# A change to a kernel

A Trainium2 kernel in raw Bass. Each change is traced through the code before it is run; then its result is given, and at the end why.

## The inputs

From the reference program:

~~~python
D_MODEL = 1024
BATCH = 1
SEQ = 512
DEPTH = 1
MIX_WIDTH = D_MODEL // 2
DN_HEADS = 4
DN_DIM = MIX_WIDTH // DN_HEADS
DN_CONV = 5
CHUNK = 64
POOL_WINDOWS = (2, 4, 8, 16)
POOL_GROUPS = 4
POOL_DIM = MIX_WIDTH // POOL_GROUPS
ML_HEADS = 4
ML_V_DIM = MIX_WIDTH // ML_HEADS
ML_QK_DIM = ML_V_DIM // 2
N_BRANCH = 3
N_EXPERTS = 32
N_GROUPS = 8
EXPERTS_PER_GROUP = N_EXPERTS // N_GROUPS
TOP_K = 2
D_EXPERT = D_MODEL // 2
MOE_BLOCK = 128
LN_EPS = 1e-5
NORM_EPS = 1e-6
SPLITS = (3 * MIX_WIDTH,
          MIX_WIDTH,
          2 * DN_HEADS,
          2 * DN_HEADS,
          MIX_WIDTH,
          ML_HEADS * ML_QK_DIM,
          ML_HEADS * ML_QK_DIM,
          MIX_WIDTH,
          MIX_WIDTH,
          2 * ML_HEADS,
          2 * ML_HEADS,
          N_BRANCH * D_MODEL)
D_IN_PROJ = sum(SPLITS)
kernel_name = 'hybrid_gdn_pool_mlstm_grouped_moe_encoder'
~~~

The reference program's inputs, by name, type and shape:

~~~text
x: float32 [1, 512, 1024]
ln_in_g: float32 [1024]
ln_in_b: float32 [1024]
w_in: float32 [1, 1024, 7200]
dn_conv_w: float32 [1, 5, 1536]
dn_a_log: float32 [1, 8]
dn_dt_bias: float32 [1, 8]
dn_norm_w: float32 [1, 512]
pool_w: float32 [1, 4, 128, 128]
pool_scale: float32 [1, 512]
ml_gate_b: float32 [1, 16]
ml_norm_w: float32 [1, 512]
w_branch: float32 [1, 3, 512, 1024]
w_out: float32 [1, 1024, 1024]
ln_mix_g: float32 [1, 1024]
ln_mix_b: float32 [1, 1024]
router_w: float32 [1024, 32]
router_b: float32 [32]
moe_w1: float32 [1, 32, 1024, 512]
moe_w3: float32 [1, 32, 1024, 512]
moe_w2: float32 [1, 32, 512, 1024]
ln_ffn_g: float32 [1, 1024]
ln_ffn_b: float32 [1, 1024]
~~~

## The kernel

This version passes the check below. Parts that the changes do not touch are left out, as marked.

~~~python
import concourse.bass as bass
from concourse import mybir
from concourse.alu_op_type import AluOpType as ALU
from contextlib import ExitStack
import numpy as np
F32 = mybir.dt.float32
F32R = mybir.dt.float32r
I32 = mybir.dt.int32
ACT = mybir.ActivationFunctionType
AX = mybir.AxisListType
P = 128
SEQ, DM = 512, 1024
NT = SEQ // P
KT = DM // P
# ... lines 15 to 25 left out
WC = KT * FE
HALF = WC // 2
NRAW, NSPLIT = 12, 3
# ... lines 29 to 39 left out
    upto, after = (j <= i), (j >= i)
# ... lines 41 to 57 left out
        half = win // 2
# ... lines 59 to 69 left out
PRODUCTS = ((0, 0), (0, 1), (1, 0))
class Chain:
    def __init__(self, eng, sem):
        self.eng, self.sem, self.n, self.base = eng, sem, 0, 0
# ... lines 74 to 89 left out
def hybrid_encoder(nc, x, ln_in_g, ln_in_b, w_in, pool_w, w_branch, w_out, ln_mix_g, ln_mix_b,
                   moe_w1, moe_w3, moe_w2, ln_ffn_g, ln_ffn_b, const, small, out):
    root = ExitStack()
    stages = [[]]
    def sem(name):
        stages[-1].append(nc.alloc_semaphore(name))
        return stages[-1][-1]
# ... lines 97 to 114 left out
    with root:
        def sb(stack, name, shape, dt=F32, side=None):
            return stack.enter_context(nc.sbuf_tensor(name, shape, dt, side=side))
# ... lines 118 to 127 left out
        mixer = ExitStack()
        yT = sb(mixer, "yT", [P, 3, NH, SEQ])
        inputs = ExitStack()
        h_part = [sb(inputs, f"h_part{i}", [P, KT, SEQ], F32R) for i in range(2)]
        attention = ExitStack()
        qkT = sb(attention, "qkT", [P, 2, NH, SEQ])
        kTok = sb(attention, "kTok", [P, NT, NH, DV])
        vTok = sb(attention, "vTok", [P, NT, NH, DV])
        beta = sb(attention, "beta", [P, NT, 8])
        cum = sb(attention, "cum", [P, NT, 24])
        gg = sb(attention, "gg", [P, NT, 24])
        mstack = ExitStack()
        mk = sb(mstack, "mk", [P, 2, SEQ])
        mq = sb(mstack, "mq", [P, NH, SEQ])
        mvx = sb(mstack, "mvx", [P, NT, NH, DV + 1])
        mrow = sb(mstack, "mrow", [P, 2, SEQ])
        acol = sb(mstack, "acol", [P, NT, 8])
        emx = sb(mstack, "emx", [P, NT, 8])
        rooms = h2[:, :, :].rearrange("p a b -> p (a b)")
        gw = [rooms[:, KT * P * i:KT * P * (i + 1)].rearrange("p (k n) -> p k n", k=KT) for i in range(2)]
        bw = [rooms[:, 2 * KT * P + NH * P * i:2 * KT * P + NH * P * (i + 1)].rearrange("p (k n) -> p k n", k=NH) for i in range(2)]
        w_rows = w_in.rearrange("(p k) n -> p k n", k=KT)
        front(nc, sem, sb, pb, cn, locals())
        next_stage()
        mlstm(nc, sem, sb, pb, cn, locals())
        next_stage()
        mstack.close()
        deltanet(nc, sem, sb, pb, cn, locals())
# ... lines 156 to 161 stand in the diff
                   norm_ready, gmul_ready, g, ln_in, lag):
    for step in range(NT + lag):
        t = step
        if t < NT:
            x_ready(t)
            for half in range(2):
                chain.add(dve.bn_stats(stats[:, t, half, :], src[:, t, 512 * half:512 * half + 512]))
            chain.wait()
            dve.bn_aggr(mv[:, t, :], stats[:, t, :, :]).then_inc(stats_ready, 1)
            dve.wait_ge(std_ready, t + 1)
            chain.link(dve.reciprocal(rstd[:, t:t + 1], rstd[:, t:t + 1]))
            dve.wait_ge(stats_ready, t + 1)
            dve.tensor_scalar(nmr[:, t:t + 1], mv[:, t, 0:1], rstd[:, t:t + 1], -1.0, ALU.mult, ALU.mult).then_inc(scale_ready, 1)
        t = step - lag
        if t >= 0:
            if t == 0:
                dve.wait_ge(ln_in, 32)
            dve.wait_ge(norm_ready, t + 1)
            dve.tensor_tensor(src[:, t, :], src[:, t, :], g, ALU.mult).then_inc(gmul_ready, 1)
def layer_norm_act(act, src, mv, rstd, nmr, eps, stats_ready, std_ready, scale_ready, norm_ready, between=None):
    for t in range(NT):
        if between is not None:
            between(t)
        act.wait_ge(stats_ready, t + 1)
        act.activation(rstd[:, t:t + 1], mv[:, t, 1:2], ACT.Sqrt, bias=eps).then_inc(std_ready, 1)
        act.wait_ge(scale_ready, t + 1)
        act.activation(src[:, t, :], src[:, t, :], ACT.Identity, scale=rstd[:, t:t + 1],
                       bias=nmr[:, t:t + 1]).then_inc(norm_ready, 1)
def front(nc, sem, sb, pb, cn, v):
# ... lines 191 to 196 left out
    st = ExitStack()
    with st:
# ... lines 199 to 211 left out
        sp = sb(st, "sp", [P, 3, NT, 16])
# ... lines 213 to 261 left out
        with nc.Block() as block:
# ... lines 263 to 284 left out
            def _(pe):
# ... lines 286 to 295 left out
                def chunk(c, between=None):
# ... lines 297 to 299 left out
                    for m in range(2):
                        if n >= 3:
                            pe.wait_ge(proj_copied, n - 2)
                        if C_MV <= starts[c] < C_MV + MW:
                            for half in range(2):
                                t = 2 * m + half
                                for k in range(KT):
                                    for a, b in PRODUCTS:
# ... lines 308 to 310 left out
                        else:
                            for k in range(KT):
                                for a, b in PRODUCTS:
# ... lines 314 to 324 left out
                for k in range(KT):
                    for a, b in PRODUCTS:
# ... lines 327 to 340 left out
                for d, tri in enumerate((cn("upto"), cn("after"))):
                    a, b = slice(4 * d, 4 * d + 4), slice(8 + 4 * d, 12 + 4 * d)
# ... lines 343 to 390 left out
            def _(act):
                act.wait_ge(eps_set, 1)
                def copy_turned(t):
                    for half in range(2):
                        act.wait_ge(turned, 2 * t + half + 1)
                        act.activation(h_part[0][:, 4 * half:4 * half + 4, t * P:(t + 1) * P],
                                       gate_banks[2 * t + half][:, :].rearrange("p (k s) -> p k s", k=4), ACT.Copy).then_inc(turn_copied, 1)
                def high(c):
# ... lines 399 to 403 left out
                    act.activation(w_part[c % 2][0], raw_room(c), ACT.Copy).then_inc(w_high, 1)
# ... lines 405 to 413 left out
                act.activation(ws_part[0], sml[:, SM_W:SM_W + KT * 32].rearrange("p (k n) -> p k n", k=KT), ACT.Copy).then_inc(ws_high, 1)
                def token_gates():
                    act.wait_ge(small_proj, 1)
                    act.activation(ab[:, :, :], gps[:, 0:128].rearrange("p (t n) -> p t n", t=NT), ACT.Copy).then_inc(small_copied, 1)
# ... lines 418 to 426 left out
                def gates(n):
                    if n == 4:
                        act.wait_ge(rows_proj, 1)
                        act.activation(nrm[0:32, 0, :], rps[0][0:32, :], ACT.Copy).then_inc(rows_copied, 1)
# ... lines 431 to 433 left out
                def copy_qkv(n):
# ... lines 435 to 437 left out
                    act.activation(raw[:, n % 3, 2:2 + SEQ], pj[n % 3][:, :], ACT.Copy).then_inc(proj_copied, 1)
# ... lines 439 to 453 left out
                for n in range(12, 16):
                    ahead(n)
                    act.wait_ge(proj_done, n + 1)
                    if n < 14:
                        act.wait_ge(rows_zero, 2)
                        for half in range(2):
                            rows = slice(QK * half, QK * half + QK)
                            last = act.activation(mq[rows, 2 * (n - 12) + half, :], pj[n % 3][rows, :], ACT.Copy)
                    else:
                        last = act.activation(mk[:, n - 14, :], pj[n % 3][:, :], ACT.Copy, scale=QK ** -0.5)
# ... lines 464 to 475 left out
                def token_copy(m):
                    act.wait_ge(tok_turned, m + 1)
                    dst = (kTok if m < 4 else vTok)[:, m % 4, :, :]
                    act.activation(dst, tp[m % 2][:, :].rearrange("p (h e) -> p h e", h=NH), ACT.Copy).then_inc(tok_copied, 1)
                square(0)
                for n in range(16, 20):
# ... lines 482 to 485 left out
                    for half in range(2):
                        last = act.activation(mvx[:, tiles + half, heads:heads + 2, 0:DV], src[:, half], ACT.Copy)
# ... lines 488 to 490 left out
                for n in range(20, 24):
# ... lines 492 to 495 left out
                    act.activation(up[:, 8:8 + SEQ], pj[n % 3][:, :], ACT.Copy).then_inc(proj_copied, 1)
# ... lines 497 to 507 left out
                for n in range(28, 32):
# ... lines 509 to 513 left out
                    act.activation(yT[:, 1, g, :], rps[g % 2][:, :], ACT.Copy,
                                   scale=sml[:, SM_NORM + 4 + g:SM_NORM + 5 + g]).then_inc(pool_done, 1)
            @block.vector
            def _(dve):
# ... lines 518 to 529 left out
                def low(c):
# ... lines 531 to 533 left out
                    dve.tensor_tensor(w_part[c % 2][1], raw_room(c), w_part[c % 2][0].bitcast(F32), ALU.subtract).then_inc(w_low_dve, 1)
                for n in range(2 * NT):
# ... lines 536 to 538 left out
                    at = (slice(None), slice(4 * half, 4 * half + 4), slice(t * P, (t + 1) * P))
                    dve.wait_ge(turn_copied, n + 1)
                    dve.tensor_tensor(h_part[1][at], gate_banks[n][:, :].rearrange("p (k s) -> p k s", k=4),
                                      h_part[0][at].bitcast(F32), ALU.subtract).then_inc(turn_low, 1)
                low(1)
                dve.wait_ge(ws_high, 1)
                dve.tensor_tensor(ws_part[1], sml[:, SM_W:SM_W + KT * 32].rearrange("p (k n) -> p k n", k=KT),
                                  ws_part[0].bitcast(F32), ALU.subtract).then_inc(ws_low, 1)
                def gates():
# ... lines 548 to 564 left out
                    dve.tensor_tensor(gg[:, :, 8:16], sp[:, 2, :, 8:16], sp[:, 1, :, 8:16], ALU.subtract).then_inc(gates_done, 1)
# ... lines 566 to 568 left out
                    for t in range(1, NT):
                        u = NT - 1 - t
                        first = dve.tensor_tensor(others[:, t, 0:4], others[:, t - 1, 0:4], gg[:, t - 1, 8:12], ALU.add)
                        second = dve.tensor_tensor(others[:, u, 4:8], others[:, u + 1, 4:8], gg[:, u + 1, 12:16], ALU.add)
                        if t < NT - 1:
                            chain.add(first)
                            chain.link(second)
                        else:
                            first.then_inc(gates_done, 1)
                            second.then_inc(gates_done, 1)
# ... lines 579 to 597 left out
                dve.tensor_tensor(acol[:, :, :], gg[:, :, 16:24], cum[:, :, 16:24], ALU.subtract).then_inc(a_done, 1)
# ... lines 599 to 622 left out
            def _(pool):
# ... lines 624 to 633 left out
                for c in POOL_LOW:
                    pool.wait_ge(proj_done, 2 * (c - 1))
                    pool.wait_ge(w_high, c + 1)
                    pool.tensor_tensor(w_part[c % 2][1], raw_room(c), w_part[c % 2][0].bitcast(F32), ALU.subtract).then_inc(w_low_pool, 1)
# ... lines 638 to 640 left out
                for g in range(4):
# ... lines 642 to 655 left out
                    pool.tensor_tensor(yT[:, 1, g, :], w, up[:, 8:8 + SEQ], ALU.subtract).then_inc(pooled, 1)
                    pool.wait_ge(pooled, g + 1)
def mlstm(nc, sem, sb, pb, cn, v):
    sml, epsc, yT, mq, mvx, mrow, acol, emx = (v[k] for k in ("sml", "epsc", "yT", "mq", "mvx", "mrow", "acol", "emx"))
    ident = v["ident"]
    st = ExitStack()
    with st:
# ... lines 663 to 680 left out
        with nc.Block() as block:
# ... lines 682 to 736 left out
            def _(act):
                def copy_scores(h):
                    if h >= 2:
                        act.wait_ge(weighted, 2 * (h - 1))
                    for j in range(NT):
                        n = 4 * h + j
                        act.wait_ge(score_done, n + 1)
                        act.activation(scores[:, h % 2, j, :], qb[n % 2][:, :], ACT.Copy).then_inc(score_copied, 1)
# ... lines 745 to 779 left out
            def _(dve):
# ... lines 781 to 828 left out
                def norm(h):
                    for t in range(NT):
                        g = h * NT + t
                        o = hs[:, t, h, :]
                        dve.tensor_scalar(o, o, mv[:, g, 0:1], rstd[:, g:g + 1], ALU.subtract, ALU.mult).then_inc(mnormed, 1)
# ... lines 834 to 846 left out
def deltanet(nc, sem, sb, pb, cn, v):
# ... lines 848 to 850 left out
    st = ExitStack()
    NB = 2 * NT
    BATCH = [(m % 2, m // 2 if m % 2 == 0 else NT - 1 - m // 2) for m in range(NB)]
    with st:
# ... lines 855 to 930 left out
        def tile(t):
            return slice(t * P, (t + 1) * P)
        def heads(ap):
            return ap[:, :].rearrange("p (h e) -> p h e", h=NH)
        def halves(ap, l, side):
            return ap.rearrange("p h (n s b) -> p h n s b", s=2, b=LEVELS[l])[:, :, :, side, :]
# ... lines 937 to 942 left out
        with nc.Block() as block:
# ... lines 944 to 981 left out
            def _(pe):
                pe.wait_ge(s_zero, 2)
                for op in order:
                    if op[0] == "fill":
                        what, c, r, k = op[1:]
                        if what == "gate":
# ... lines 988 to 992 left out
                            for a, b in PRODUCTS:
# ... lines 994 to 1104 left out
            def _(act):
                act.wait_ge(eg_arg, 1)
                act.activation(eg[:, :, :, :], eg[:, :, :, :], ACT.Exp).then_inc(eg_ready, 1)
                def high(g):
# ... lines 1109 to 1113 left out
                    act.activation(gw_part[g % 2][0], gw[g % 2], ACT.Copy).then_inc(gw_high, 1)
                high(0)
                high(1)
                for op in order:
# ... lines 1118 to 1144 left out
                    elif kind == "turn":
                        act.wait_ge(turn_done, m + 1)
                        act.activation(tn[:, m % 4, :, :], heads(pr[1]), ACT.Copy).then_inc(tn_copied, 1)
                    elif kind == "again":
                        l = op[2]
                        act.wait_ge(again_done, at_again(m, l) + 1)
                        act.activation(halves(tn[:, m % 4, :, :], l, d), halves(heads(lv[d]), l, d), ACT.Copy).then_inc(again_copied, 1)
                    elif kind == "y1":
                        act.wait_ge(y1_done, at_level(m, op[2]) + 1)
                        act.wait_ge(y1_cleared, at_level(m, op[2]) + 1)
                        act.activation(halves(y1s[:, d, :, :], op[2], d), packed(lv[d], 0, op[2]),
                                       ACT.Copy).then_inc(y1_copied, 1)
                    elif kind == "write" and m < NB // 2:
                        act.wait_ge(o_done, m + 1)
                        act.activation(oT[:, :, tile(t)], heads(sc[m % 2]), ACT.Copy).then_inc(o_taken, 1)
# ... lines 1160 to 1171 left out
            def _(dve):
# ... lines 1173 to 1176 left out
                chain.add(dve.tensor_tensor(eg[:, :, 1, :], cum[:, :, 8:16], cum[:, :, 0:8], ALU.subtract))
                chain.wait()
                dve.tensor_copy(eg[:, :, 2, :], cum[:, :, 8:16]).then_inc(eg_arg, 1)
                def low(g):
# ... lines 1181 to 1185 left out
                    dve.tensor_tensor(gw_part[g % 2][1], gw[g % 2], gw_part[g % 2][0].bitcast(F32), ALU.subtract).then_inc(gw_low, 1)
                low(0)
                low(1)
                for op in order:
# ... lines 1190 to 1210 left out
                    col = slice(4 * d, 4 * d + 4)
                    if kind == "gram":
# ... lines 1213 to 1216 left out
                        chain.link(dve.tensor_tensor(dd, heads(pr[0]), bc(cum[:, t, col], 2, P), ALU.subtract))
# ... lines 1218 to 1235 left out
                    elif kind == "p2":
# ... lines 1237 to 1239 left out
                        dve.tensor_tensor(old, old, packed(lv[d], 1, l), ALU.subtract).then_inc(t_updated, 1)
                    elif kind == "read":
# ... lines 1242 to 1245 left out
                        dve.tensor_tensor(r, vTok[:, t, :, :], r, ALU.subtract).then_inc(r_ready, 1)
# ... lines 1247 to 1289 left out
                        pool.tensor_tensor(ot[:, i % 2, :, :], mt[:, m % 4, :, :], bc(cn(f"level{d}_{LEVELS[l]}"), 1, NH),
                                           ALU.mult).then_inc(ot_ready, 1)
def weight_units(count):
    units = []
    for e in range(count + 1):
        if e < count:
            units += [("w1", e, 0), ("w1", e, 1), ("w3", e, 0), ("w3", e, 1)]
        if e >= 1:
            units += [("w2", e - 1, 0), ("w2", e - 1, 1)]
    return units
def carve(room, *sizes):
    views, at = [], 0
    for n in sizes:
        views.append(room[:, at:at + n])
        at += n
    return views
def back(nc, sem, sb, pb, cn, v):
    w_in, w_branch, w_out = v["w_in"], v["w_branch"], v["w_out"]
    cst, sml, epsc, yT, h2 = (v[k] for k in ("cst", "sml", "epsc", "yT", "h2"))
    ident, ones = v["ident"], v["ones"]
    raw = v["wraw"]
    dram = {name: v["moe_" + name].rearrange("e (p k) n -> e p (k n)", p=P) for name in ("w1", "w3", "w2")}
    FT = FE // P
    TE = NT * NE
    st = ExitStack()
    with st:
        with ExitStack() as first:
            hT = sb(first, "h2T", [P, KT, SEQ])
            small_a = sb(first, "small_a", [P, HALF])
# ... lines 1319 to 1324 stand in the diff
        xg = sb(st, "xg", [SLOTS, 2, DM])
        xs = sb(st, "xs", [P, 2, KT, 2, SLOTS], F32R)
        hc = sb(st, "hc", [P, 2, FE])
        s1, sl, s3, act_t = (sb(st, n, [P, FT, SLOTS]) for n in ("s1", "sl", "s3", "act_t"))
        ys = sb(st, "ys", [SLOTS, 2, DM])
        rows_all = sb(st, "rows_all", [SLOTS, 2, NE + OVER], I32)
        flag = sb(st, "flag", [1, 1 + OVER], I32)
        gate_tok = sb(st, "gate_tok", [P, 2, NT])
        stats, mv, rstd = sb(st, "stats2", [P, NT, 2, 6]), sb(st, "mv2", [P, NT, 2]), sb(st, "rstd2", [P, NT])
        onek = sb(st, "onek", [P, 2, NT, NE])
        wo = raw[:, 8:12, :].rearrange("p (r a) (b n) -> p r (a b) n", r=2, n=512)
        merged = raw[:, 6:8, :].rearrange("p a (b n) -> p (a b) n", n=SEQ)
        free_at = COFF["upto"][0]
        lng, lnb = cst[:, free_at:free_at + DM], cst[:, free_at + DM:free_at + 2 * DM]
        sco, posk, sk = carve(cst[:, free_at + 2 * DM:], TE, 2 * NT, 4 * NT)
        sco, sk = sco.rearrange("p (t e) -> p t e", t=NT), sk.rearrange("p (a t) -> p a t", a=4)
        gf, bf, scratch = lng, lnb, cst[:, free_at:free_at + 2 * DM]
        sel, rank, mask, earlier, m23, table, place_one = carve(
            small_a, TE, TE, TE, 5 * NE, NE, 2 * NT * 2 * NE, 2 * NT * SLOTS)
        gw_col, bw_col = carve(place_one, KT * NE, KT * NE)
        lgt, pk, hi, lo, g3, gm, gts, sums, gcol, bcol, bias = carve(
            small_b, TE, 2 * TE, 2 * NT * NG, 2 * NT * NG, 3 * NT * NG, 2 * NT, 6 * NT * NG, 2 * NE, KT, KT, NE)
        tok = lambda ap: ap.rearrange("p (t e) -> p t e", t=NT)
        sel, rank, mask, lgt = tok(sel), tok(rank), tok(mask), tok(lgt)
        earlier = earlier.rearrange("p (t e) -> p t e", t=NT + 1)
        table = table.rearrange("p (i c e) -> p i c e", c=2, e=NE)
        place_one = place_one.rearrange("p (i s) -> p i s", s=SLOTS)
        pk = pk.rearrange("p (i e) -> p i e", e=NE)
        hi, lo = (r.rearrange("p (g a) -> p g a", a=2) for r in (hi, lo))
# ... lines 1354 to 1375 left out
        cp = pb(st, "cp")
        yp, gp, lp = [hb[0], hb[1], yb[0]], gb, tx
        AT_ROWS = TE + NE
        AT_SPARE = AT_ROWS + 2 * NE
        AT_SUMS = AT_SPARE + 2 * OVER
        class Count:
            def __init__(self, sem, base=0):
                self.sem, self.base = sem, base
        class Signals:
            def __init__(self, first=None):
                units = len(weight_units(NE))
                self.by_name = {}
                def put(name, total):
                    self.by_name[name] = Count(sem("moe_" + name)) if first is None else Count(first.by_name[name].sem, total)
                    return self.by_name[name]
                self.w_in = [put(f"w_in{i}", 16 * (units // NRAW)) for i in range(NRAW)]
                self.gathered = [put(f"gathered{i}", 8 * NE) for i in range(2)]
                self.scattered = [put(f"scattered{i}", 8 * NE) for i in range(2)]
                self.hi_done, self.lo_done, self.split_used = (put(n, 4 * NE) for n in ("hi_done", "lo_done", "split_used"))
                self.w2_used, self.y_ready = put("w2_used", 2 * NE), put("y_ready", 2 * NE)
                (self.x_turned, self.xhi_done, self.xlo_done, self.h1_copied, self.h3_copied, self.h1_turned, self.h3_turned,
                 self.h1_summed, self.h3_summed, self.silu_done, self.act_done) = (put(n, NE) for n in (
                     "x_turned", "xhi_done", "xlo_done", "h1_copied", "h3_copied", "h1_turned", "h3_turned",
                     "h1_summed", "h3_summed", "silu_done", "act_done"))
        assert len(weight_units(NE)) % NRAW == 0
        S = Signals()
        S2 = Signals(S)
        kept_in, wo_in, h_in = [sem(f"kept_in{i}") for i in range(KT // 2)], [sem(f"wo_in{i}") for i in range(2)], [sem(f"h_in{i}") for i in range(NT)]
# ... lines 1404 to 1409 stand in the diff
            sem(n) for n in ("mg_turned", "mg_turn_copied", "mg_logits", "mg_logit_set", "mg_scores"))
        mask_done, earlier_done, pos_done = sem("mg_mask"), sem("mg_earlier"), sem("mg_pos")
        table_done, place_done, rows_summed, rows_done = (sem("mg_" + n) for n in ("table", "place", "rows_summed", "rows"))
        spare_done, spare_summed, over_ready = sem("mg_spare"), sem("mg_spare_summed"), sem("mg_over_ready")
        zeroed = sem("moe_zeroed")
        y_in = [sem(f"y_in{t}") for t in range(NT)]
        lnf_in, out_stored = sem("ln3_in"), sem("out_done")
        fstats_ready, fstd_ready, o_ready = (sem(f"ln3_{n}") for n in ("stats", "std", "o"))
        dve_chain = sem("back_dve_chain")
        def wait(eng, count, value):
            if value > 0:
                eng.wait_ge(count.sem, count.base + value)
        def place_of(units, which, e, half):
            q = units.index((which, e, half))
            return q % NRAW, 16 * (q // NRAW + 1)
        def split_unit(e, which, half):
            return 4 * e + (0 if which == "w1" else 2) + half
        def first_weights(sp, places):
            for q in places:
                which, e, half = weight_units(NE)[q]
                sp.dma_start(raw[:, q, :], dram[which][e][:, half * HALF:(half + 1) * HALF]).then_inc(S.w_in[q].sem, 16)
        def sync_program(sp, S, count, expert, begun, between=None):
            units = weight_units(count)
            for q, (which, e, half) in enumerate(units):
                if q < begun:
                    continue
                if q >= NRAW:
                    before, eb, hb_ = units[q - NRAW]
# ... lines 1438 to 1441 left out
                sp.dma_start(raw[:, q % NRAW, :], expert(sp, dram[which], e)[:, half * HALF:(half + 1) * HALF])\
# ... lines 1443 to 1466 left out
        def tensor_program(pe, S, count, between=None):
# ... lines 1468 to 1474 left out
            def first_products(e, which, half):
# ... lines 1476 to 1484 left out
                for kk in range(4):
                    lhs = xs[:, e % 2, 4 * half + kk, :, :].rearrange("p a s -> p (a s)")
                    cols = slice(kk * FE, (kk + 1) * FE)
                    pe.matmul(bank[:, :], lhs, whi[:, u % NSPLIT, cols], start=(half == 0 and kk == 0), stop=False)
                    last = pe.matmul(bank[:, :], lhs, wlo[:, u % NSPLIT, cols], start=False, stop=(half == 1 and kk == 3))
# ... lines 1490 to 1502 left out
            def second_products(e, half):
# ... lines 1504 to 1508 left out
                for kk in range(2):
                    k = 2 * half + kk
                    for c in range(2):
                        cols = slice(kk * DM + c * 512, kk * DM + c * 512 + 512)
# ... lines 1513 to 1533 left out
        def scalar_program(act, S, count):
            units = weight_units(count)
            def high(u):
# ... lines 1537 to 1540 left out
                wait(act, S.split_used, u + 1 - NSPLIT)
                act.activation(whi[:, u % NSPLIT, :], raw[:, room, :], ACT.Copy).then_inc(S.hi_done.sem, 1)
            def x_high(e):
                wait(act, S.x_turned, e + 1)
                wait(act, S.split_used, 4 * (e - 1))
                act.activation(xs[:, e % 2, :, 0, :], tx[:, :].rearrange("p (k s) -> p k s", k=KT), ACT.Copy).then_inc(S.xhi_done.sem, 1)
            def copy_h1(e):
                wait(act, S.split_used, 4 * e + 2)
                wait(act, S.h1_turned, e)
                act.activation(hc[:, 0, :], hb[0][:, :], ACT.Copy).then_inc(S.h1_copied.sem, 1)
            def copy_h3(e):
                wait(act, S.split_used, 4 * e + 4)
                wait(act, S.h3_turned, e)
                act.activation(hc[:, 1, :], hb[1][:, :], ACT.Copy).then_inc(S.h3_copied.sem, 1)
# ... lines 1555 to 1558 left out
            def take_y(e):
                wait(act, S.w2_used, 2 * e + 2)
                wait(act, S.scattered[e % 2], 16 * (e // 2))
                for c in range(2):
                    act.activation(ys[:, e % 2, c * 512:c * 512 + 512], yb[c][0:SLOTS, :], ACT.Copy).then_inc(S.y_ready.sem, 1)
# ... lines 1564 to 1581 left out
        def vector_program(dve, S, count, begun=0, between=None):
            units = weight_units(count)
            def low(u):
# ... lines 1585 to 1588 left out
                dve.tensor_tensor(wlo[:, u % NSPLIT, :], raw[:, room, :], whi[:, u % NSPLIT, :].bitcast(F32), ALU.subtract).then_inc(S.lo_done.sem, 1)
            def x_low(e):
                wait(dve, S.xhi_done, e + 1)
                dve.tensor_tensor(xs[:, e % 2, :, 1, :], tx[:, :].rearrange("p (k s) -> p k s", k=KT),
                                  xs[:, e % 2, :, 0, :].bitcast(F32), ALU.subtract).then_inc(S.xlo_done.sem, 1)
# ... lines 1594 to 1607 left out
            x_low(0)
            for e in range(count + 1):
                if e >= 1:
                    product(e - 1)
                low(4 * e + 2)
                low(4 * e + 3)
                low(4 * e + 4)
                if e + 1 < count:
                    x_low(e + 1)
                if e < count:
                    sum_h1(e)
                low(4 * e + 5)
                if between is not None:
                    between(e)
        def blocks_left(eng):
            eng.wait_ge(over_ready, 1)
            return eng.value_load(flag[0:1, 0:1], min_val=0, max_val=OVER)
        def further(eng, w, e):
            ex = eng.value_load(flag[0:1, e + 1:e + 2], min_val=0, max_val=NE - 1)
            return w[bass.ds(ex, 1)].rearrange("o p n -> (o p) n")
        with nc.Block() as block:
            @block.sync
            def _(sp):
                for row, col in ((v["ln_mix_g"], gcol), (v["ln_mix_b"], bcol)):
                    sp.dma_start(col, row.rearrange("o (p k) -> (o p) k", k=KT)).then_inc(col_in, 16)
                for c in range(KT):
                    sp.dma_start(sig[:, c, :], v["kept_dram"][0, c]).then_inc(kept_in[c // 2], 16)
                    sp.dma_start(merged[:, c, :], v["kept_dram"][1, c]).then_inc(kept_in[c // 2], 16)
                for half in range(2):
# ... lines 1637 to 1650 stand in the diff
                def between(q):
                    if q == 6 * 8:
                        sp.wait_ge(over_ready, 1)
                        sp.dma_start(gf, v["ln_ffn_g"].to_broadcast([P, DM])).then_inc(lnf_in, 16)
                        sp.dma_start(bf, v["ln_ffn_b"].to_broadcast([P, DM])).then_inc(lnf_in, 16)
                sync_program(sp, S, NE, lambda eng, w, e: w[e], NRAW, between)
                left = blocks_left(sp)
                all_scattered(sp, S, NE)
                with sp.If(left > 0):
                    sync_program(sp, S2, OVER, further, 0)
                    all_scattered(sp, S2, OVER)
                for t in range(NT):
                    sp.dma_start(yr[:, t, :, :], v["y_dram"].rearrange("(s q) d -> s q d", q=2)[t * P:(t + 1) * P, :, :]).then_inc(y_in[t], 16)
                for t in range(NT):
                    sp.wait_ge(o_ready, t + 1)
                    sp.dma_start(v["out"][t * P:(t + 1) * P, :], h2[:, t, :]).then_inc(out_stored, 16)
                sp.wait_ge(out_stored, 16 * NT)
            @block.tensor
            def _(pe):
                for c in range(KT):
                    if c >= 3:
                        pe.wait_ge(part_done, c - 2)
                    for k in range(NH):
                        last = pe.matmul(yp[c % 3][:, :], h2[:, k, c * P:(c + 1) * P], yT[:, 0, k, :],
                                         start=(k == 0), stop=(k == NH - 1))
# ... lines 1676 to 1691 stand in the diff
                    pe.wait_ge(res_done, 2 * t + 2)
                    for half in range(2):
                        if t >= 1:
                            pe.wait_ge(turn_copied, 2 * t + half - 1)
                        for k in range(4):
                            last = pe.transpose(gp[half][:, k * P:(k + 1) * P], h2[:, t, 4 * half + k::KT], ident)
                        last.then_inc(turned, 1)
                def logits(t):
                    if t == NT - 1:
                        pe.wait_ge(logit_set, t)
                    for k in range(KT):
                        if k % 4 == 0:
                            pe.wait_ge(turn_copied, 2 * t + k // 4 + 1)
                        last = pe.matmul(lp[:, t * NE:(t + 1) * NE], hT[:, k, t * P:(t + 1) * P], wc[:, k, :],
                                         start=(k == 0), stop=(k == KT - 1))
                    last.then_inc(logit_done, 1)
                for t in range(NT):
                    project(t, 0)
                    if t >= 1:
                        turn(t - 1)
                    if t == 2:
                        pe.wait_ge(router_set, 1)
                    if t >= 2:
                        logits(t - 2)
                    if t < NT - 1:
                        project(t, 1)
                    else:
                        project(t, 1, range(4))
                        logits(t - 1)
                        project(t, 1, range(4, KT))
                turn(NT - 1)
                logits(NT - 1)
                pe.wait_ge(mask_done, 1)
                pe.matmul(cp[:, 0:TE], cn("before"), mask.rearrange("p t e -> p (t e)"), start=True, stop=False)
                pe.wait_ge(earlier_done, 4)
                pe.matmul(cp[:, 0:TE], ones, earlier[:, 0:NT, :].rearrange("p t e -> p (t e)"), start=False, stop=True)
                pe.matmul(cp[:, TE:TE + NE], ones, earlier[:, NT, :], start=True, stop=True).then_inc(pos_done, 1)
                pe.wait_ge(table_done, 1)
                for i in range(2 * NT):
                    if i % NT == 0:
                        pe.wait_ge(place_done, i // NT + 1)
                    last = pe.matmul(cp[0:SLOTS, AT_ROWS:AT_ROWS + 2 * NE], place_one[:, i, :],
                                     table[:, i, :, :].rearrange("p c e -> p (c e)"), start=(i == 0), stop=(i == 2 * NT - 1))
                last.then_inc(rows_summed, 1)
                def between(e):
                    if e == 2:
                        pe.wait_ge(spare_done, 1)
                        for i in range(2 * NT):
                            last = pe.matmul(cp[0:SLOTS, AT_SPARE:AT_SPARE + 2 * OVER], spare_one[:, i, :],
                                             spare_table[:, i, :, :].rearrange("p c b -> p (c b)"), start=(i == 0), stop=(i == 2 * NT - 1))
                        last.then_inc(spare_summed, 1)
                tensor_program(pe, S, NE, between)
                left = blocks_left(pe)
                with pe.If(left > 0):
                    all_scattered(pe, S, NE)
# ... lines 1747 to 1752 stand in the diff
                        act.activation(hT[:, 4 * half:4 * half + 4, t * P:(t + 1) * P],
                                       gp[half][:, :].rearrange("p (k s) -> p k s", k=4), ACT.Copy).then_inc(turn_copied, 1)
                    if t == NT - 1:
                        copy_turned(0)
                    act.wait_ge(stats_ready, t + 1)
                    act.activation(rstd[:, t:t + 1], mv[:, t, 1:2], ACT.Sqrt, bias=epsc[:, 0:1]).then_inc(std_ready, 1)
                    if t < NT - 1:
                        copy_turned(0)
                    copy_turned(1)
                act.wait_ge(logit_set, NT)
                act.activation(sco, lgt, ACT.Sigmoid).then_inc(score_done, 1)
                scalar_program(act, S, NE)
                left = blocks_left(act)
                with act.If(left > 0):
                    all_scattered(act, S, NE)
                    scalar_program(act, S2, OVER)
                for t in range(NT):
                    act.wait_ge(fstats_ready, t + 1)
                    act.activation(rstd[:, t:t + 1], mv[:, t, 1:2], ACT.Sqrt, bias=epsc[:, 3:4]).then_inc(fstd_ready, 1)
            @block.vector
            def _(dve):
                chain = Chain(dve, dve_chain)
                chain.add(dve.memset(earlier[:, 0, :], 0.0))
                rk = rank.rearrange("p t (g e) -> p (t g) e", e=EPG)
                chain.add(dve.tensor_copy(rk, bc(cn("place"), 1, NT * NG)))
                dve.wait_ge(col_in, 32)
                wr = sml[:, SM_RW:SM_RW + KT * NE].rearrange("p (k n) -> p k n", k=KT)
                chain.add(dve.tensor_tensor(wc, wr, bc(gcol, 2, NE), ALU.mult))
                chain.link(dve.tensor_tensor(bwc, wr, bc(bcol, 2, NE), ALU.mult))
                chain.add(dve.tensor_reduce(sums[:, 0:NE], wc.rearrange("p k e -> p e k"), AX.X, ALU.add))
                chain.link(dve.tensor_reduce(sums[:, NE:2 * NE], bwc.rearrange("p k e -> p e k"), AX.X, ALU.add))
# ... lines 1784 to 1795 stand in the diff
                def residual(t, half):
                    n = 2 * t + half
                    dve.wait_ge(out_done, n + 1)
                    r = h2[:, t, half * 512:half * 512 + 512]
                    dve.scalar_tensor_tensor(r, r, ALPHA, yp[n % 3][:, :], ALU.mult, ALU.add).then_inc(res_done, 1)
                def router_logits(t):
                    dve.wait_ge(logit_done, max(t, NT - 2) + 1)
                    dve.scalar_tensor_tensor(lgt[:, t, :], lp[:, t * NE:(t + 1) * NE], rstd[:, t:t + 1], bias,
                                             ALU.mult, ALU.add).then_inc(logit_set, 1)
                def scaled(t):
                    chain.add(dve.scalar_tensor_tensor(h2[:, t, :], h2[:, t, :], mv[:, t, 0:1], lng, ALU.subtract, ALU.mult))
                def shifted(t):
                    dve.scalar_tensor_tensor(h2[:, t, :], h2[:, t, :], rstd[:, t:t + 1], lnb, ALU.mult, ALU.add).then_inc(h2_ready, 1)
                for t in range(NT):
                    dve.wait_ge(h_in[t], 16)
                    residual(t, 0)
                    if t == NT - 1:
                        for before in range(t):
                            router_logits(before)
                    residual(t, 1)
                    dve.wait_ge(res_done, 2 * t + 2)
                    for half in range(2):
                        chain.add(dve.bn_stats(stats[:, t, half, :], h2[:, t, 512 * half:512 * half + 512]))
                    chain.wait()
                    dve.bn_aggr(mv[:, t, :], stats[:, t, :, :]).then_inc(stats_ready, 1)
                    dve.wait_ge(stats_ready, t + 1)
                    dve.wait_ge(std_ready, t + 1)
                    chain.link(dve.reciprocal(rstd[:, t:t + 1], rstd[:, t:t + 1]))
                    if t == 0:
# ... lines 1825 to 1842 left out
                def later_wins(s):
                    chain.add(dve.tensor_tensor(rk[:, :, s:], rk[:, :, s:], gt_by[s - 1], ALU.subtract))
# ... lines 1845 to 1894 left out
                for k in range(2):
                    i = slice(NT * k, NT * k + NT)
# ... lines 1897 to 1899 left out
                dve.tensor_tensor(wlo[:, 0, :], raw[:, 0, :], whi[:, 0, :].bitcast(F32), ALU.subtract).then_inc(S.lo_done.sem, 1)
# ... lines 1901 to 1903 left out
                def spare_rows():
# ... lines 1905 to 1911 left out
                    chain.add(dve.tensor_tensor(extra[:, 2, :], extra[:, 1, :], extra[:, 0, :], ALU.subtract))
# ... lines 1913 to 1945 left out
                        spare_rows()
                    if e == 3:
                        spare_experts()
                vector_program(dve, S, NE, 1, between)
                left = blocks_left(dve)
                with dve.If(left > 0):
                    all_scattered(dve, S, NE)
                    vector_program(dve, S2, OVER)
                def taken(t):
                    dve.wait_ge(y_in[t], 16)
                    r = h2[:, t, :]
                    chain.link(dve.scalar_tensor_tensor(r, yr[:, t, 0, :], gate_tok[:, 0, t:t + 1], r, ALU.mult, ALU.add))
                    chain.link(dve.scalar_tensor_tensor(r, yr[:, t, 1, :], gate_tok[:, 1, t:t + 1], r, ALU.mult, ALU.add))
                    for half in range(2):
                        chain.add(dve.bn_stats(stats[:, t, half, :], h2[:, t, 512 * half:512 * half + 512]))
                    chain.wait()
                    dve.bn_aggr(mv[:, t, :], stats[:, t, :, :]).then_inc(fstats_ready, 1)
                    dve.wait_ge(fstats_ready, t + 1)
                def normed(t):
                    r = h2[:, t, :]
                    chain.link(dve.scalar_tensor_tensor(r, r, mv[:, t, 0:1], gf, ALU.subtract, ALU.mult))
                    dve.wait_ge(fstd_ready, t + 1)
                    chain.link(dve.reciprocal(rstd[:, t:t + 1], rstd[:, t:t + 1]))
                    dve.scalar_tensor_tensor(r, r, rstd[:, t:t + 1], bf, ALU.mult, ALU.add).then_inc(o_ready, 1)
                dve.wait_ge(lnf_in, 32)
                for t in range(NT):
                    taken(t)
                    normed(t)
# ... lines 1974 to 1980 stand in the diff
                pool.wait_ge(h2_out, 16 * NT)
                pool.wait_ge(rows_done, 1)
                pool_program(pool, S, NE, 0)
                left = blocks_left(pool)
                all_scattered(pool, S, NE)
                with pool.If(left > 0):
                    pool_program(pool, S2, OVER, NE)
                    all_scattered(pool, S2, OVER)
def kernel(**inputs):
    import numpy as _np
    import concourse.bacc as _bacc
    from concourse import mybir as _mybir
    from concourse.bass_utils import run_bass_kernel_spmd as _run
    a = {k: _np.asarray(v) for k, v in inputs.items()}
    rows = lambda t: _np.broadcast_to(_np.reshape(t, (1, -1)), (P, t.size))
    by_part = lambda t: _np.reshape(t, (P, -1))
    column = lambda t: _np.reshape(t, (-1, P)).T
    w_in = a["w_in"][0]
    gate_cols = _np.concatenate([w_in[:, C_A:C_A + 16], w_in[:, C_I:C_I + 16]], axis=1)
    small = _np.concatenate([
        _np.reshape(_np.transpose(_np.reshape(a["dn_conv_w"][0], (TAPS, 12, P)), (2, 1, 0)), (P, 60)),
        column(a["dn_norm_w"][0]), column(a["pool_scale"][0]), column(a["ml_norm_w"][0]),
        by_part(gate_cols), rows(a["dn_a_log"][0]), rows(a["dn_dt_bias"][0]), rows(a["ml_gate_b"][0]),
        rows(a["router_b"]), by_part(a["router_w"])], axis=1)
    arrays = {
        "x": a["x"][0], "ln_in_g": a["ln_in_g"][None], "ln_in_b": a["ln_in_b"][None], "w_in": w_in,
        "pool_w": a["pool_w"][0], "w_branch": a["w_branch"][0], "w_out": a["w_out"][0],
        "ln_mix_g": a["ln_mix_g"], "ln_mix_b": a["ln_mix_b"], "moe_w1": a["moe_w1"][0], "moe_w3": a["moe_w3"][0],
# ... lines 2009 to 2023 left out
~~~

## The check

Each version is built for the chip and then run in the instruction-level simulator with its race detector on. The run must end, and the outputs must be finite and agree with the reference within bounds. A version can fail by a data race, a semaphore race, a deadlock, NaN or inf, wrong values, a read of memory that it has not written, or a refusal by the build. The simulator fills memory that was never written with NaN and refuses most reads of bytes that still belong to an earlier tile.

## Change 1, to the kernel above

~~~diff
--- before.py
+++ after.py
@@ -156,6 +156,10 @@
         next_stage()
         attention.close()
         inputs.close()
+        with ExitStack() as early:
+            wo_lo = sb(early, "wo_lo", [P, 2, KT, 512], F32R, side="right")
+            merged_lo = sb(early, "merged_lo", [P, KT, SEQ], F32R, side="right")
+            wo_hi = sb(early, "wo_hi", [P, 2, KT, 512], F32R, side="right")
         wraw = sb(root, "wraw", [P, NRAW, HALF], side="right")
         back(nc, sem, sb, pb, cn, locals())
 def layer_norm_dve(dve, chain, src, stats, mv, rstd, nmr, x_ready, stats_ready, std_ready, scale_ready,
@@ -1319,6 +1323,10 @@
             sig = sb(first, "sig", [P, KT, SEQ])
             small_b = sb(first, "small_b", [P, 2 * FE])
         v["mixer"].close()
+        with ExitStack() as second:
+            sb(second, "below_merged_hi", [P, NSPLIT * 2 * HALF])
+            merged_hi = sb(second, "merged_hi", [P, KT, SEQ], F32R)
+        merged_part, wo_part = (merged_hi, v["merged_lo"]), (v["wo_hi"], v["wo_lo"])
         with ExitStack() as last:
             yr = sb(last, "yr", [P, NT, 2, DM])
         whi, wlo = sb(st, "whi", [P, NSPLIT, HALF], F32R), sb(st, "wlo", [P, NSPLIT, HALF], F32R)
@@ -1404,6 +1412,7 @@
         ln_in, col_in, h2_out = sem("ln2_in"), sem("ln2_col_in"), sem("h2_out")
         branch_done, part_done, merged_sum = (sem("mg_" + n) for n in ("branch_done", "part_done", "merged_sum"))
         col_scaled, col_summed = sem("mg_col_scaled"), sem("mg_col_summed")
+        merged_high, merged_low, wo_high, wo_low = (sem("mg_" + n) for n in ("merged_high", "merged_low", "wo_high", "wo_low"))
         out_done, res_done, router_set = sem("mg_out_done"), sem("mg_res_done"), sem("mg_router_set")
         stats_ready, std_ready, h2_ready = (sem(f"ln2_{n}") for n in ("stats", "std", "h"))
         turned, turn_copied, logit_done, logit_set, score_done = (
@@ -1637,14 +1646,14 @@
                     sp.dma_start(wo[:, half, :, :], w_out.rearrange("(k p) n -> p k n", p=P)[:, :, half * 512:half * 512 + 512]).then_inc(wo_in[half], 16)
                 sp.dma_start(lng, v["ln_mix_g"].to_broadcast([P, DM])).then_inc(ln_in, 16)
                 sp.dma_start(lnb, v["ln_mix_b"].to_broadcast([P, DM])).then_inc(ln_in, 16)
-                first_weights(sp, range(6))
+                first_weights(sp, range(2))
                 sp.wait_ge(branch_done, KT)
                 for t in range(NT):
                     sp.dma_start(h2[:, t, :], v["h_dram"][t * P:(t + 1) * P, :]).then_inc(h_in[t], 16)
                 for t in range(NT):
                     if t == NT - 1:
                         sp.wait_ge(out_done, 2 * NT)
-                        first_weights(sp, range(6, 8))
+                        first_weights(sp, range(2, 8))
                     sp.wait_ge(h2_ready, t + 1)
                     sp.dma_start(v["h2_dram"][t * P:(t + 1) * P, :], h2[:, t, :]).then_inc(h2_out, 16)
                 first_weights(sp, range(8, NRAW))
@@ -1676,16 +1685,19 @@
                     last.then_inc(branch_done, 1)
                 pe.wait_ge(col_scaled, 1)
                 pe.matmul(cp[:, AT_SUMS:AT_SUMS + 2 * NE], ones, sums, start=True, stop=True).then_inc(col_summed, 1)
-                pe.wait_ge(merged_sum, KT)
                 def project(t, half, ks=range(KT)):
                     n = 2 * t + half
                     if n < 2:
-                        pe.wait_ge(wo_in[half], 16)
+                        pe.wait_ge(wo_low, 4 * half + 4)
+                        pe.wait_ge(part_done, KT - 1 + n)
                     if n >= 3:
                         pe.wait_ge(res_done, n - 2)
                     for k in ks:
-                        last = pe.matmul(yp[n % 3][:, :], merged[:, k, t * P:(t + 1) * P], wo[:, half, k, :],
-                                         start=(k == 0), stop=(k == KT - 1))
+                        if n == 0:
+                            pe.wait_ge(merged_low, k + 1)
+                        for a, b in PRODUCTS:
+                            last = pe.matmul(yp[n % 3][:, :], merged_part[a][:, k, t * P:(t + 1) * P], wo_part[b][:, half, k, :],
+                                             start=(k == 0 and a + b == 0), stop=(k == KT - 1 and a == 1))
                     if k == KT - 1:
                         last.then_inc(out_done, 1)
                 def turn(t):
@@ -1747,6 +1759,13 @@
                     tensor_program(pe, S2, OVER)
             @block.scalar
             def _(act):
+                for c in range(KT):
+                    if c % 4 == 0:
+                        act.wait_ge(wo_in[c // 4], 16)
+                    act.activation(wo_part[0][:, c // 4, 2 * (c % 4):2 * (c % 4) + 2, :], wo[:, c // 4, 2 * (c % 4):2 * (c % 4) + 2, :],
+                                   ACT.Copy).then_inc(wo_high, 1)
+                    act.wait_ge(merged_sum, c + 1)
+                    act.activation(merged_hi[:, c, :], merged[:, c, :], ACT.Copy).then_inc(merged_high, 1)
                 for t in range(NT):
                     def copy_turned(half):
                         act.wait_ge(turned, 2 * t + half + 1)
@@ -1784,12 +1803,24 @@
                 chain.add(dve.tensor_scalar(sums[:, 0:NE], sums[:, 0:NE], 1.0 / DM, None, ALU.mult))
                 chain.wait()
                 dve.sem_inc(col_scaled, 1)
+                def merged_rest(c):
+                    dve.wait_ge(merged_high, c + 1)
+                    dve.tensor_tensor(merged_part[1][:, c, :], merged[:, c, :], merged_hi[:, c, :].bitcast(F32), ALU.subtract).then_inc(merged_low, 1)
+                def weight_rest(c):
+                    ks = slice(2 * (c % 4), 2 * (c % 4) + 2)
+                    dve.wait_ge(wo_high, c + 1)
+                    dve.tensor_tensor(wo_part[1][:, c // 4, ks, :], wo[:, c // 4, ks, :], wo_part[0][:, c // 4, ks, :].bitcast(F32),
+                                      ALU.subtract).then_inc(wo_low, 1)
                 for c in range(KT):
                     dve.wait_ge(kept_in[c // 2], 64)
                     dve.wait_ge(branch_done, c + 1)
                     dve.tensor_tensor(sig[:, c, :], sig[:, c, :], yp[c % 3][:, :], ALU.mult).then_inc(part_done, 1)
                     dve.wait_ge(part_done, c + 1)
                     dve.tensor_tensor(merged[:, c, :], merged[:, c, :], sig[:, c, :], ALU.add).then_inc(merged_sum, 1)
+                    if c >= 1:
+                        merged_rest(c - 1)
+                    weight_rest(c)
+                merged_rest(KT - 1)
                 dve.wait_ge(col_summed, 1)
                 chain.add(dve.tensor_copy(bias, cp[:, AT_SUMS + NE:AT_SUMS + 2 * NE]))
                 dve.tensor_tensor(wc, wc, bc(cp[:, AT_SUMS:AT_SUMS + NE], 1, KT), ALU.subtract).then_inc(router_set, 1)
@@ -1974,7 +2005,7 @@
             @block.gpsimd
             def _(pool):
                 v["zero_last"](pool)
-                pool.wait_ge(merged_sum, KT)
+                pool.wait_ge(out_done, 2 * NT)
                 for i in range(2):
                     pool.memset(xg[:, i, :], 0.0).then_inc(zeroed, 1)
                 pool.wait_ge(zeroed, 2)
~~~

### Trace

1. Hunks in order.
- `hybrid_encoder`: three right-side F32R tensors `wo_lo`, `merged_lo`, `wo_hi` are allocated and freed before `wraw`.
- `back`: `below_merged_hi` and `merged_hi` are allocated and freed before `yr`. The tuples `merged_part` and `wo_part` are formed.
- Four semaphores are added: `merged_high`, `merged_low`, `wo_high`, `wo_low`.
- sync: the early weights shrink to raw slots 0-1. Slots 2-7 wait for `out_done` 8.
- tensor: the `merged_sum` wait goes. `project` uses three products, with waits on `wo_low`, `part_done` and `merged_low`.
- scalar: a new loop of high copies.
- vector: `merged_rest` and `weight_rest` are interleaved with the merge loop.
- gpsimd: the wait before the `xg` memset becomes `out_done` 8.

2. Right-side addresses. `HALF` = 8·512/2 = 2048 floats, so one raw slot is 8 KiB and `wraw` is 96 KiB, ending at the right limit R. `wo_lo` is 32 KiB, R-32 to R, which is slots 8-11. `merged_lo` is 16 KiB, slots 6-7. `wo_hi` is 32 KiB, slots 2-5. The sum of 80 KiB is below the 96 KiB that already fits. `wo = raw[:, 8:12, :]`, rearranged as (r a)(b n), has the same linear order as [2, 8, 512], and `merged` has the order [8, 512]. So the low parts are exactly in place over their sources. `merged_lo[:, c]` = `merged[:, c]` minus high reads and writes the same address, element by element, with no shifted overlap. The Trainium skill's hazard for overlapping operands concerns single-source operations in 2x_2P with shifted halves. This is `tensor_tensor` with no shift.

3. Left-side addresses. Let B be the bottom of `yT`, which is 24 KiB. `first` is stacked above it: `h2T` B+24 to 40, `small_a` 40 to 48, `sig` 48 to 64, `small_b` 64 to 68. After `v["mixer"].close()` the pointer is back at B. `below_merged_hi` is 3·2·2048·4 = 48 KiB, so `merged_hi` is B+48 to 64, exactly `sig`. Later owners of this range are `xg` (8 KiB, 48 to 56) and `xs` (128·SLOTS bytes). The definition of SLOTS is left out. At 64 `xs` ends at B+64. At 32, `hc` fills up to 64. In both cases `stats`, `mv` and `rstd`, which DVE writes during projection, stand past `s1` and `ys`, beyond 64.

4. Does `merged_hi[:, c]` destroy live `sig`? The write follows `act.wait_ge(merged_sum, c + 1)`, and merge c is the last reader of `sig[:, c]`. For c=0 the wait is 1 and DVE may be at `sig[:, 1]`, another column. For c=7 the wait is 8. The DMA into `sig[:, c]` was awaited by DVE through `kept_in[c // 2]` at 64 before that merge. The columns stay apart.

5. Who overwrites `merged_hi` before the last projection? `xg` memset now follows `pool.wait_ge(out_done, 2 * NT)`. `xs` is written in `x_high` after `x_turned`, which needs a gather, later still. `whi` and `wlo` lie below B+48. `v["zero_last"](pool)` is not printed, but it already ran while `sig` was live. Nothing printed writes the range in the window.

6. Raw slots. Early DMAs go to slots 0 and 1, outside the 80 KiB. Slots 2-7 are issued at t=3 after `out_done` 8, when every PE read of `wo_hi` and `merged_lo` is complete. Slots 8-11 are issued after the loop, later than the same wait. Each `S.w_in[q]` still gets one first increment of 16, q=0..11, and `sync_program` begins at NRAW. ACT and DVE reads of `wo` and `merged` precede `wo_low` and `merged_low`, which PE awaited. The reuse is ordered.

7. Can the ACT/DVE interleave hang? ACT c=0: `wo_in[0]` 16, high copy (`wo_high` 1), wait `merged_sum` 1, `merged_high` 1. DVE c=0: merge (`merged_sum` 1), `weight_rest(0)` waits `wo_high` 1, already possible. DVE c=1: merge (2), `merged_rest(0)` waits `merged_high` 1, then `weight_rest(1)` waits `wo_high` 2, which ACT issues with no need beyond `merged_sum` 1. c=4: ACT waits `wo_in[1]`, a DMA that sync issues before its `branch_done` wait. c=7: DVE `merged_sum` 8, `merged_rest(6)`, `weight_rest(7)`, then `merged_rest(7)` with `merged_high` 8 from ACT. PE's branch loop waits only `part_done` c-2 and runs ahead. It then needs `col_scaled`, given before the DVE loop. No cycle forms.

8. Read-after-write on DVE. `merged_rest(c)` reads `merged[:, c]`, written on the same engine. The Trainium skill (VectorE) says the DRAIN does not make that safe. Here the chain is `merged_sum` to ACT to `merged_high` to DVE, so it is semaphore-ordered. `weight_rest` reads `wo` through DMA, ACT, then `wo_high`. Both are covered.

9. PE waits for operands. n=0: `wo_low` 4 covers c=0..3, hence k 0..7 of half 0. For each k, `merged_low` k+1 covers low column k and, through DVE's own wait, high column k. n=1: `wo_low` 8. n≥2 inherits all of it, since project(0,0) walked all k. The removed `merged_sum` wait has another duty, though: PSUM reuse of `yp`.

10. PSUM. Bank 0 was used by c=0,3,6; the reader of c=6 gives `part_done` 7, and n=0 waits KT-1+0 = 7. Bank 1: c=1,4,7, and n=1 waits 8. Bank 2: c=2,5, earlier. n=3 waits `res_done` 1, the reader of n=0; n=7 waits 5, the reader of n=4. While n=0 writes bank 0, DVE may read bank 1 for c=7, a different bank. `cp` is read by DVE after `col_summed`, and PE's next `cp` write follows `mask_done`. No collision arises.

11. Accumulation flags. PRODUCTS gives (0,0),(0,1),(1,0). Start holds only at k=0, product (0,0); stop only at k=7, a==1, the last product. The split call `range(4)` then `range(4, KT)` has no second start, and `logits` in between goes to `lp`, another bank. `out_done` is attached only when k ends at 7, so the total is 8. The counts agree.

12. Values. hi·hi + hi·lo + lo·hi is the form used for the input projection, with residual lo·lo dropped. `merged_part[a]` indexes the stationary operand and `wo_part[b]` the moving one, each with (hi, lo) in order. Both are F32R, 128 columns against 512, one bank. The high writes are ACT Copy to SBUF F32R; the low writes subtract a `.bitcast(F32)` high. Close router ties could flip by the tiny error, but `h2` already rests on such split products.

13. Names and resources. `v["merged_lo"]`, `v["wo_hi"]` and `v["wo_lo"]` are in `locals()` at the `back` call. `merged_high` and its siblings are made before the block. Freed handles used over later tensors are the same device as `sig` and `yr`. The semaphore total cannot be formed; four more is small growth. ACT's new loop ends before its `turned` waits, and PE reaches `turn(0)` only after project(1,0), which needs nothing from that later ACT work.

14. Weighing. No fault was found. The riskiest access is `merged_hi` over `sig` and later `xg`, closed by `act.wait_ge(merged_sum, c + 1)` and `pool.wait_ge(out_done, 2 * NT)`. Next is `wo_hi` over slots 2-5, closed by moving `first_weights(sp, range(2, 8))` behind `out_done`. Remaining doubt lies in unprinted lines and in numerical margin at the router. The forecast is a pass.

Verdict before the run: it passes the check (chance of passing: 88 in 100).

### Result

The version passed the check.

## Why change 1 passed

A near version failed with a data race:

~~~text
PsumBankConflict: PSUM bank conflict (core 0): DVE READ(hb0) and the earlier PE WRITE(hb0) both use PSUM bank 3, partitions 0-31, and nothing orders them: the earlier instruction is PE instruction #2621 and engine DVE is only synchronized with PE instructions through #2607.
Prior Instruction I-7808 :  PE Matmult out=[dt.float32@hb0_set:[[512, 128], [1, 512]]] in=[dt.float32r@wo_hi_set+1024:[[8192, 128], [1, 512]], dt.float32r@merged_lo_set+1024:[[4096, 128], [1, 128]]] start_tensor_calc=False stop_tensor_calc=False tile_size=(128, 128) tile_position=(0, 0) 
[cut]
~~~

From that version to this one:

~~~diff
--- before.py
+++ after.py
@@ -1690,4 +1690,5 @@
                     if n < 2:
                         pe.wait_ge(wo_low, 4 * half + 4)
+                        pe.wait_ge(part_done, KT - 1 + n)
                     if n >= 3:
                         pe.wait_ge(res_done, n - 2)
~~~

The easiest place to break is reuse of the `yp` PSUM banks, because the change removes `pe.wait_ge(merged_sum, KT)`. In the kernel before the change that wait put every DVE read of a branch product before the first projection.

The new waits on operands do not replace it. `project(0, 0)` needs `wo_low` 4, given in DVE trip c=3. Its k=2 needs `merged_low` 3, also trip 3. The branch loop's last wait is `part_done` 5, trip 4. The read of `yp[0]` in trip c=6 stays open.

The near version's message shows this. `merged_lo_set+1024` and `wo_hi_set+1024` are k=2 of half 0, t=0, product (1, 0), writing `hb0`, which is `yp[0]`. From #2607 to #2621 are 14 instructions. Counting matmuls only, these are four for c=7, one on `sums` and nine for k=0..2, so #2607 is the last matmul of c=6. The DVE read is then likely the `sig` multiply of c=6.

`pe.wait_ge(part_done, KT - 1 + n)` closes it: n=0 waits 7, the reader of c=6; n=1 waits 8, the reader of c=7. n=2 follows n=1 on PE, and its bank was last read at c=5. The rule comes from the message and the Trainium skill (PSUM): two engines on one bank and quadrant must be ordered.

On a chip. No chip run of this version is shown, and a pass in the simulator leaves that open.

The trace in hindsight. Step 10 decided it, after step 9 asked what else the removed wait guarded: 7 covers the reader of c=6, 8 the reader of c=7, the bank of n=2 was read before either, and from n=3 on `res_done` orders the reuse. The near version's message confirms that hazard. Step 14 ranked `merged_hi` over `sig` as riskiest and left this wait out, though step 10 had closed it. The pass settles, in the simulator, the doubts on numerical margin at the router and on the semaphore total. Step 3 rested on left-out lines for SLOTS but tried both 64 and 32; step 5 left `zero_last` unprinted.

To carry over. When one coarse wait is replaced by finer waits on operands, list the PSUM banks that the old wait also freed, and check that each first new write waits for that bank's last reader.
